# A change to a kernel

A Trainium2 kernel in raw Bass. Each change is traced through the code before it is run; then its result is given, and at the end why.

## The inputs

From the reference program:

~~~python
D_MODEL = 1024
BATCH = 1
SEQ = 256
DEPTH = 2
PLE_DIM = 256
N_MIXERS = 2
D_FF = 2816
FFN_HALF = 0.5
MLA_HEADS = 16
MLA_Q_RANK = 512
MLA_KV_RANK = 256
MLA_NOPE = 64
MLA_ROPE = 32
MLA_V = 64
ROPE_THETA = 10000.0
FOX_HEADS = 16
FOX_HEAD_DIM = 64
Q_BLOCK = 128
EPS = 1e-6
N_MLA_LAYERS = (DEPTH + N_MIXERS - 1) // N_MIXERS
N_FOX_LAYERS = DEPTH // N_MIXERS
DEPTH_2 = 1
CHUNK = 64
CONV_A_GROUPS = 8
CONV_A_GROUP_DIM = D_MODEL // 16
CONV_A_DIM = CONV_A_GROUPS * CONV_A_GROUP_DIM
CONV_A_WIDTH = 3
DN_HEADS = 4
DN_HEAD_DIM = D_MODEL // 8
DN_DIM = DN_HEADS * DN_HEAD_DIM
DN_CONV_WIDTH = 4
MIX_DIM = CONV_A_DIM + DN_DIM
IN_PROJ_DIM = 3 * CONV_A_DIM + 4 * DN_DIM + 2 * DN_HEADS
N_GROUPS = 4
EXPERTS_PER_GROUP = 8
N_EXPERTS = N_GROUPS * EXPERTS_PER_GROUP
TOP_K = 2
EXPERT_FF = D_MODEL // 2
MOE_BLOCK = 128
_drawn_inputs = setup_inputs
def setup_inputs(seed=0):
    out = dict(first_inputs(seed))
    for name, value in second_inputs(seed + 1).items():
        if name != "x":
            out[name + "_2"] = value
    return out
def setup_inputs(seed=0):
    import zlib
    import numpy as np
    out = dict(_drawn_inputs(seed))
    spreads = {}
    factors = {'dn_norm_g_2': 3.085, 'conv_a_norm_g_2': 2.703, 'ffn_norm_g_2': 2.696}
    for name, (base, spread) in spreads.items():
        noise = np.random.default_rng([zlib.crc32(name.encode()), seed]).standard_normal(out[name].shape)
        drawn = base * np.exp(spread * noise) if base else spread * noise
        out[name] = __import__('jax').numpy.asarray(drawn.astype(out[name].dtype))
    for name, factor in factors.items():
        out[name] = (out[name] * factor).astype(out[name].dtype)
    return out
~~~

## The kernel

This version passes the check below. Parts that the changes do not touch are left out, as marked.

~~~python
from contextlib import ExitStack
import numpy as np
import concourse.bass as bass
from concourse import mybir
P = 128
T = 256
D = 1024
KD = D // P
DEPTH = 2
FF = 2816
FFC = FF // P
PLE = 256
EPS = 1e-6
H = 16
QR, KVR, NOPE, ROPE, DV = 512, 256, 64, 32, 64
QK = NOPE + ROPE
# ... lines 17 to 55 left out
RING_KB, MOE_KB = CT * P * 4 // 1024, MCT * P * 4 // 1024
def dense_chunks_before(place):
    lo, hi = place * MOE_KB, (place + 1) * MOE_KB
    under = [j for j in range(RING) if j * RING_KB < hi and (j + 1) * RING_KB > lo]
# ... lines 60 to 100 left out
        self.eng, self.sem, self.n = eng, sem, 0
    def done(self, ins):
        self.n += 1
        ins.then_inc(self.sem, 1)
    def settled(self):
        self.eng.wait_ge(self.sem, self.n)
    def link(self, ins):
        self.done(ins)
        self.settled()
def two_block_kernel(nc, xT, pT, pos, par, weights, experts, out):
    with ExitStack() as ctx:
        def sb(name, shape, dt=F32):
            return ctx.enter_context(nc.sbuf_tensor("sb_" + name, shape, dt))
        def rounded_view(name, shape):
            with nc.sbuf_tensor("sb_" + name, shape, F32R) as view:
                return view
        def sem(name):
            return ctx.enter_context(nc.semaphore(name))
# ... lines 119 to 122 left out
        with nc.sbuf_tensor("sb_tokens", [P, 2, 2, H, QK], F32) as tokens:
# ... lines 124 to 133 left out
        lnv = sb("lnv", [P, 2, 2 * T])
# ... lines 135 to 144 left out
        eps_col = sb("eps_col", [P, 1])
# ... lines 146 to 151 left out
        v_tok = sb("v_tok", [P, 2, D])
# ... lines 153 to 163 left out
        q_lat = attn[:, 22 * P:22 * P + 2 * QR].rearrange("p (c n) -> p c n", c=2)
        kv_lat = attn[:, 22 * P + 2 * QR:22 * P + 2 * QR + 2 * KVR].rearrange("p (c n) -> p c n", c=2)
# ... lines 166 to 169 left out
        small = sb("small", [P, 512])
# ... lines 171 to 174 left out
        mix_r, lat_ss, pe_ss, lat_r, lat_scale = (small[:, i:i + n] for i, n in ((256, 2), (258, 4), (262, 2), (264, 4), (268, 4)))
        def head_stats(i):
            n = 8 if i < 2 else 4
            return [small[:, lo + 16 * i:lo + 16 * i + 2 * n].rearrange("p (c n) -> p c n", n=n) for lo in (280, 376)]
# ... lines 179 to 182 left out
        gated_slots = gate_rows[:, 2048:4096].rearrange("p (c s) -> p c s", c=2)
        slots_T = gate_rows[:, 4096:6144]
        gathered = gate_rows[:, 6144:7168].rearrange("p (k s) -> p k s", s=P)
        y_slots = gate_rows[:, 7168:8192]
        h_tok = v_tok
        dense_act = oT[:, 0:4, :]
        partial = sq[:, 0:4, :].rearrange("p a t -> p (a t)").rearrange("p (b n) -> p b n", b=2)
        qkv_pad = scratch[:, 0:12 * PADQ].rearrange("p (n t) -> p n t", t=PADQ)
        u_pad = scratch[:, 12 * PADQ:12 * PADQ + 4 * PADU].rearrange("p (n t) -> p n t", t=PADU)
        a_h = qT[:, 0:4, :]
        a_b = qT[:, 4:8, :]
        z_gate = qT[:, 8:12, :]
        y_a = qT[:, 12:16, :]
        qkv = kT[:, 0:12, :]
        convt = kT[:, 12:16, :]
        mixT = oT
        B = [ctx.enter_context(nc.psum_tensor(f"bank{i}", [P, 512], F32)) for i in range(8)]
        OUTB = B[4:8]
        def turned_part(part):
            return B[2 + part][:, :].rearrange("p (m s) -> p m s", s=P)[:, :, 0:CAP]
        par_in, x_in, p_in, pos_in = sem("par_in"), sem("x_in"), sem("p_in"), sem("pos_in")
        slot_in = [sem(f"slot_in{j}") for j in range(RING)]
        ring_free = sem("ring_free")
        moe_in = [sem(f"moe_in{j}") for j in range(MOE_RING)]
        moe_free = sem("moe_free")
        consts = sem("consts")
        pool_step = sem("pool_step")
        act_step = sem("act_step")
        dve_step = sem("dve_step")
        h_ready = sem("h_ready")
        norm_sq, norm_sum, norm_rstd, norm_out = sem("norm_sq"), sem("norm_sum"), sem("norm_rstd"), sem("norm_out")
        high_in, low_in, x_full, x_high, x_low, act_parts = (
            sem("high_in"), sem("low_in"), sem("x_full"), sem("x_high"), sem("x_low"), sem("act_parts"))
        gu_ready, sig_ready, glu_step, act_ready, acc_ready = (
            sem("gu_ready"), sem("sig_ready"), sem("glu_step"), sem("act_ready"), sem("acc_ready"))
# ... lines 218 to 225 stand in the diff
        turned, pt_ready, pv_done = sem("turned"), sem("pt_ready"), sem("pv_done")
        o_scaled, o_turned, o_ready = sem("o_scaled"), sem("o_turned"), sem("o_ready")
        qk_used, qk_padded, dec_rows = sem("qk_used"), sem("qk_padded"), sem("dec_rows")
        f_ready, f_abs, f_ln, logf_ready, dec_sum, dec_ready = (
            sem("f_ready"), sem("f_abs"), sem("f_ln"), sem("logf_ready"), sem("dec_sum"), sem("dec_ready"))
        ple_e = sem("ple_e")
        silu_in, silu_e, z_exp = sem("silu_in"), sem("silu_e"), sem("z_exp")
        ba_ready, ba_abs, ba_ln, bg_ready = sem("ba_ready"), sem("ba_abs"), sem("ba_ln"), sem("bg_ready")
        rows_ready, gdiff, gdecay, dn_qk, dn_ready = (
            sem("rows_ready"), sem("gdiff"), sem("gdecay"), sem("dn_qk"), sem("dn_ready"))
        tok_ready, tok_scaled = sem("tok_ready"), sem("tok_scaled")
        inv_p, inv_p_sb, inv_x, inv_done = sem("inv_p"), sem("inv_p_sb"), sem("inv_x"), sem("inv_done")
        dn_pe, dn_sb = sem("dn_pe"), sem("dn_sb")
        mix_ready = sem("mix_ready")
        rt_ready, rt_max, rt_exp, rt_gate, rt_rows, rt_free = (
            sem("rt_ready"), sem("rt_max"), sem("rt_exp"), sem("rt_gate"), sem("rt_rows"), sem("rt_free"))
        turn_h, h_tok_in, counted, slots_in, slots_turned, slots_T_in, peak_in = (
            sem("turn_h"), sem("h_tok_in"), sem("counted"), sem("slots_in"), sem("slots_turned"), sem("slots_T_in"),
            sem("peak_in"))
        gather_sum, gather_act, gather_dve = sem("gather_sum"), sem("gather_act"), sem("gather_dve")
        ex_gu, ex_exp, ex_step, ex_act, y_act, y_dve, ex_scatter, ex_added = (
            sem("ex_gu"), sem("ex_exp"), sem("ex_step"), sem("ex_act"), sem("y_act"), sem("y_dve"),
            sem("ex_scatter"), sem("ex_added"))
        part_in, ex_turned = [sem("part_in_gate"), sem("part_in_up")], sem("ex_turned")
        ex_down, dense_used = sem("ex_down"), sem("dense_used")
        out_done = sem("out_done")
        def col(name, i=0, n=1):
            return params[:, COL[name] + i:COL[name] + i + n]
        def rep(ap, n):
            return ap.rearrange("p (a t) -> p a t", a=1).to_broadcast([ap.shape[0], n, ap.shape[1]])
        silu_tmp = [v_tok[:, 0, :].rearrange("p (n t) -> p n t", t=T), v_tok[:, 1, :].rearrange("p (n t) -> p n t", t=T),
                    mixT[:, 4:8, :]]
        vflat = v_tok[:, :, :].rearrange("p a n -> p (a n)")
        DELTA = {
            "decay": sq[:, 0:4, :].rearrange("p a t -> p (a t)").rearrange("p (c t) -> p c t", t=P),
# ... lines 261 to 307 left out
        def _(pool):
            st = Steps(pool, pool_step)
            st.link(nc.gpsimd.memset(eps_col[:], EPS))
# ... lines 311 to 335 left out
            nc.gpsimd.memset(small[:, 511:512], 0.0).then_inc(consts, 1)
# ... lines 337 to 339 left out
            for odd, lo in ((0, 96), (1, 32)):
                nc.gpsimd.memset(kT[lo:lo + 1, odd:H:2, :], 1.0).then_inc(qk_padded, 1)
        @block.tensor
        def _(pe):
# ... lines 344 to 360 left out
            def split_tile(n, i, width=1):
                return high[:, n % HIGH, i * P:(i + width) * P], ring_lo[:, n % RING, i * P:(i + width) * P]
            def split_x(k, c0=0, c1=T):
                return x_hi[:, k, c0:c1], x_lo[:, k, c0:c1]
            class Tiles:
                def __init__(self, name, split=False):
                    self.at, self.i, self.name, self.split = PLAN[name], 0, name, split
                def next(self, c0=0, c1=P, width=1, hold=False):
                    n, i = self.at + self.i // CT, self.i % CT
                    if self.split:
                        if i == 0:
                            pe.wait_ge(low_in, SPLIT_AT[self.name] + self.i // CT + 1)
                        self.i += width
                        return split_tile(n, i, width)
                    if i == 0:
                        chunk_in(n)
                    self.i += width
                    return ring[:, n % RING, i * P + c0:(i + width - 1) * P + c1]
# ... lines 379 to 447 left out
            def attention(first, kq):
                for i in range(H + 5):
# ... lines 450 to 466 left out
                    if 3 <= i <= H + 2:
# ... lines 468 to 472 left out
                        lo = DV * (hd % 4)
                        mm(ob[:, lo:lo + DV], pT_sb[:, a % 2, 0:P], v0, True, True)
                        mm(ob[:, T + lo:T + lo + DV], pT_sb[:, a % 2, P:2 * P], v0, True, False)
                        mm(ob[:, T + lo:T + lo + DV], pT_sb[:, a % 2, 2 * P:3 * P], v1, False, True, pv_done)
# ... lines 477 to 507 left out
            def latent_cols(k, c0, c1):
                n = latents + k // 3
                return ring[:, n % RING, (k % 3) * D + c0:(k % 3) * D + c1]
            for k in range(KD):
                if k % 3 == 0:
                    chunk_in(latents + k // 3)
                pe.wait_ge(hg_ready, k + 1)
                for c in range(2):
                    mm(B[c][:, 0:KVR + ROPE], hn[:, k, c * P:(c + 1) * P], latent_cols(k, QR, QR + KVR + ROPE), k == 0,
                       k == KD - 1, lin_ready if k == KD - 1 else None)
            pe.wait_ge(mix_sq, 4)
            for c in range(2):
                for k in range(KD):
                    mm(B[3][:, c:c + 1], sq[:, k, c * P:(c + 1) * P], ones[:, 0:1], k == 0, k == KD - 1,
                       mix_sum if c and k == KD - 1 else None)
# ... lines 523 to 529 left out
            for k in range(KD):
# ... lines 531 to 533 left out
                for c in range(2):
                    mm(OUTB[2 + c][:, :], hn[:, k, c * P:(c + 1) * P], latent_cols(k, 0, QR), k == 0, k == KD - 1,
# ... lines 536 to 538 left out
            def token_units(lin, chunk, i, lat, nk, width):
                for c in range(2):
                    bank = bank_free(LIN[lin] + 2 * i + c)
                    for k in range(nk):
                        mm(bank[:, 0:width], oT[:, lat + k, c * P:(c + 1) * P],
                           ring[:, chunk % RING, (i % 2 * nk + k) * width:(i % 2 * nk + k + 1) * width], k == 0,
# ... lines 545 to 553 left out
            def turn_heads(which, first):
                for p in (first, first + 1):
                    pe.wait_ge(tok_normed, p // 4 + 1 if which else 2 + p // 2 + 1)
                    turn((3 if which else 11) + p, lambda j, c: tokens[:, which, c, 2 * p + j, :], QK)
# ... lines 558 to 577 left out
            attention(0, lambda i, q0, q1, k0, k1: (qT[0:QK, i, q0:q1], kT[0:QK, i, k0:k1]))
# ... lines 579 to 592 left out
            lf = [small[:, c * H:(c + 1) * H] for c in range(2)]
# ... lines 594 to 654 left out
            beta, glog = small[:, 0:8], small[:, 8:16]
# ... lines 656 to 747 left out
            def four_tiles(at, t, width=4):
                i = at + t // MCT
                return moe_ring[:, MOE_PLACE[i % MOE_RING], (t % MCT) * P:(t % MCT + width) * P]
# ... lines 751 to 875 left out
                        if not first:
                            pe.wait_ge(act_ready, base + (m + 1 - EC))
                            for o in range(KD):
                                end = o == KD - 1
                                mul(OUTB[o // 2][:, (o % 2) * T:(o % 2 + 1) * T], four_tiles(down0, 8 * m + o, 1),
                                    dense_act[:, m, :], start and m == 0 and o % 2 == 0,
                                    (moe_free if m == EC - 1 else dense_used) if end else None,
                                    (2 if last else 6) if m == EC - 1 else 1)
                            if m == EC - 1:
                                late[0] = 1
                    if first:
                        nc.tensor.matmul(B[2][:, 0:T], ident[:], hn[:, 0, :], start=True, stop=True,
                                         skip_group_check=True).then_inc(moe_free, 4)
                expert(0, 0, 0, first=True)
                expert(0, 1, 4, start=True)
                with pe.Fori(0, NE // 2 - 1) as r:
                    expert(r, 2, 10)
                    expert(r, 3, 16)
                    assert late[0]
                expert(NE // 2 - 1, 2, 10, last=True)
                late[0] = 0
                nc.tensor.transpose(B[0][:, 0:P], ident[:], ident[:]).then_inc(acc_ready, 1)
            assert owed[0] == 0
            pe.wait_ge(peak_in, 1)
            most = pe.value_load(peak[0:1, 0:1])
            with pe.If(most < CAP + 1):
                moe_gathered()
            with pe.Else():
                moe_dense()
            norm_sums("final", KD)
            assert owed[0] <= 1
        @block.scalar
        def _(act_e):
            st = Steps(act_e, act_step)
            def squares(name, src, nk, src_sem, counts):
                for i in range(nk // 2):
# ... lines 912 to 918 stand in the diff
                st.link(nc.scalar.activation(lnv[:, n % 2, 0:T], B[2][:, 0:T], ACT.Ln, bias=eps_col[:, 0:1], scale=1.0 / dim))
                nc.scalar.activation(rstd[:, n % 2, :], lnv[:, n % 2, 0:T], ACT.Exp, scale=-0.5).then_inc(norm_rstd, 1)
            def norm(name, src, nk, dim, src_sem, counts):
                squares(name, src, nk, src_sem, counts)
                root(name, dim)
            def updates(name):
                product = {"ffn2_0": "mla_o", "ffn2_1": "fox_o", "ffn_2": "mix_out"}.get(name)
                if product:
                    return lin_free, lambda i: LIN[product] + i + 1
                return h_ready, lambda i: H_AT[name] + i + 1
            def residual_norm(name):
                norm(name, h[:], KD, D, *updates(name))
            def head_norms(first, n, ready, src, parts, dim, done, before, root_parts=None):
                root_parts = root_parts or parts
                def square(i):
                    act_e.wait_ge(*ready(i))
                    if i >= 2:
                        act_e.wait_ge(hn_sum, first + i - 1)
                    nc.scalar.activation(sqh[0:parts, (first + i) % 2, :, :].rearrange("p a t -> p (a t)"), src(i),
                                         ACT.Square).then_inc(hn_sq, 1)
                square(0)
                square(1)
                for i in range(0, n, 2):
                    if i + 2 < n:
                        square(i + 2)
                    for j in (i, i + 1):
                        g = first + j
                        act_e.wait_ge(hn_sum, g + 1)
                        st.done(nc.scalar.activation(lnv[0:root_parts, g % 2, :], B[2 + g % 2][0:root_parts, :], ACT.Ln,
                                                     bias=eps_col[0:root_parts, 0:1], scale=1.0 / dim))
                    st.settled()
                    for j in (i, i + 1):
                        g = first + j
                        if before + j - 1 > 0:
                            act_e.wait_ge(done, before + j - 1)
                        nc.scalar.activation(rsh[0:root_parts, g % 2, :], lnv[0:root_parts, g % 2, :], ACT.Exp,
                                             scale=-0.5).then_inc(hn_rs, 1)
                    if i + 3 < n:
                        square(i + 3)
            def sigmoid(out, x, done):
                st.link(nc.scalar.activation(out, x, ACT.Exp, scale=-1.0))
                st.link(nc.scalar.activation(out, out, ACT.Ln, bias=ones[:, 0:1]))
                nc.scalar.activation(out, out, ACT.Exp, scale=-1.0).then_inc(done, 1)
# ... lines 962 to 966 left out
            def dense_ffn(name):
# ... lines 968 to 978 left out
                root(name, D)
# ... lines 980 to 984 left out
                def sigmoid_part(c, b, reg=0):
                    act_e.wait_ge(gu_ready, reg + (GU[name] + c + 1))
                    nc.scalar.activation(expg[:, b, :], B[b][:, 0:T], ACT.Exp, scale=-1.0).then_inc(sig_ready, 1)
# ... lines 988 to 997 left out
            def split_norm(name, base, after_split):
                high_part(base, wait=after_split)
                squares(name, h, KD, *updates(name))
                root(name, D)
                for k in range(KD):
                    act_e.wait_ge(norm_out, OUT_AT[name] + k + 1)
                    nc.scalar.activation(x_hi[:, k, :], oT[:, k, :], ACT.Copy).then_inc(x_high, 1)
            def highs(base, g, last, done=[1]):
                if g == 0:
                    done[0] = 1
                while done[0] <= min((16 * g + 15) // CT + 1, last):
                    high_part(base + done[0])
                    done[0] += 1
            def attention(first):
                for i in range(H + 5):
                    if i < H:
                        a = first + i
                        act_e.wait_ge(row_max, a + 1)
                        if i >= 2:
                            act_e.wait_ge(turned, a - 1)
                        for b, (c0, c1) in enumerate(((0, P), (P, 3 * P))):
                            ins = nc.scalar.activation(probs[:, a % 2, c0:c1], B[a % 2][:, c0:c1], ACT.Exp,
                                                       bias=nmax[:, a, b:b + 1], accum_out=psums[:, b, a:a + 1])
                        ins.then_inc(expd, 1)
                    if i >= 8 and i % 4 == 0:
                        four = (i - 8) // 4
                        act_e.wait_ge(o_turned, first // 4 + four + 1)
                        nc.scalar.activation(oT[:, 2 * four:2 * four + 2, :].rearrange("p a t -> p (a t)"),
                                             B[4 + four][:, :], ACT.Copy).then_inc(o_ready, 1)
            def ple(layer):
                name = f"ple_{layer}"
                residual_norm(name)
                for m in range(KD):
                    act_e.wait_ge(lin_ready, LIN[name] + m + 1)
                    if m >= 2:
                        act_e.wait_ge(lin_free, LIN[name] + m - 1)
                    nc.scalar.activation(expg[:, m % 2, :], OUTB[(LIN[name] + m) % 4][:, 0:T], ACT.Exp,
                                         scale=-1.0).then_inc(ple_e, 1)
            act_e.wait_ge(par_in, 16)
# ... lines 1037 to 1053 stand in the diff
                    ins = nc.scalar.activation(squared[:, 2 * i + c, 0:width], banks[c][:, 0:width], ACT.Square,
                                               scale=mix_r[:, c:c + 1], accum_out=lat_ss[:, 2 * i + c:2 * i + c + 1])
                st.link(ins)
                st.link(nc.scalar.activation(lnv[:, i, 8:10], lat_ss[:, 2 * i:2 * i + 2], ACT.Ln, bias=eps_col[:, 0:1],
                                             scale=1.0 / width))
                nc.scalar.activation(lat_r[:, 2 * i:2 * i + 2], lnv[:, i, 8:10], ACT.Exp, scale=-0.5).then_inc(lat_rstd, 1)
            def turned_out(t, dst, scale):
                act_e.wait_ge(tp_ready, t + 1)
                for j in range(len(scale)):
                    w = 2 * T // len(scale)
                    rows = dst.shape[0]
                    ins = nc.scalar.activation(dst[:, j * w:(j + 1) * w], B[t % 4][0:rows, j * w:(j + 1) * w], ACT.Copy,
                                               scale=scale[j][0:rows])
                ins.then_inc(tp_free, 1)
            def flat_rows(t, lo, n=2, rows=P):
                return t[0:rows, lo:lo + n, :].rearrange("p a t -> p (a t)")
            def heads_out(which, first):
                for p in (first, first + 1):
                    turned_out((3 if which else 11) + p, flat_rows(kT if which else qT, 2 * p, rows=QK),
                               [col("mla_kn") if which else gq[:, 0:1]])
            def head_squares(i):
                lin, n = ("mla_k", 512) if i < 2 else ("mla_q", 384)
                for c in range(2):
                    unit = LIN[lin] + 2 * (i if i < 2 else i - 2) + c
                    act_e.wait_ge(lin_ready, unit + 1)
                    if i >= 2:
                        act_e.wait_ge(head_ss, i - 1)
                    nc.scalar.activation(squared[:, 2 * (i % 2) + c, 0:n], OUTB[unit % 4][:, 0:n],
                                         ACT.Square).then_inc(head_sq, 1)
            def head_roots(i):
                ss, rs = head_stats(i)
                act_e.wait_ge(head_ss, i + 1)
                ln = lnv[:, i % 2, 16:16 + 2 * ss.shape[2]].rearrange("p (c n) -> p c n", c=2)
                st.link(nc.scalar.activation(ln, ss, ACT.Ln, bias=eps_col[:, 0:1], scale=1.0 / QK))
                nc.scalar.activation(rs, ln, ACT.Exp, scale=-0.5).then_inc(head_rs, 1)
            latent_norm(0, B[0:2], KVR)
            turned_out(0, flat_rows(oT, 4), [col("g_kv_lat", j) for j in range(2)])
            latent_norm(1, OUTB[2:4], QR)
# ... lines 1092 to 1115 left out
            st.link(nc.scalar.activation(small[:, 96:128], small[:, 64:96], ACT.Exp, scale=-1.0))
            nc.scalar.activation(small[:, 128:160], small[:, 96:128], ACT.Ln, bias=ones[:, 0:1]).then_inc(f_ln, 1)
# ... lines 1118 to 1139 left out
            st.done(nc.scalar.activation(small[:, 64:72], small[:, 32:40], ACT.Exp, scale=-1.0))
            st.done(nc.scalar.activation(small[:, 88:92], col("a_log", 0, 4), ACT.Exp))
            st.link(nc.scalar.activation(small[:, 72:80], small[:, 48:56], ACT.Exp, scale=-1.0))
            nc.scalar.activation(small[:, 80:88], small[:, 72:80], ACT.Ln, bias=ones[:, 0:1]).then_inc(ba_ln, 1)
# ... lines 1144 to 1168 left out
            st.done(nc.scalar.activation(DELTA["decay"], DELTA["decay"], ACT.Exp))
            st.done(nc.scalar.activation(DELTA["egrow"].rearrange("p c t -> p (c t)"), B[1][:, :], ACT.Exp))
            nc.scalar.activation(small[:, 144:160], small[:, 128:144], ACT.Exp).then_inc(gdecay, 1)
# ... lines 1172 to 1180 left out
            for i in range(2):
                act_e.wait_ge(rt_max, i + 1)
                c0, n, d0 = ((40, 4, 44), (200, 1, 201))[i]
                nc.scalar.activation(route[:, :, d0:d0 + n], route[:, :, c0:c0 + n], ACT.Exp).then_inc(rt_exp, 1)
# ... lines 1185 to 1188 left out
            def moe_gathered():
# ... lines 1190 to 1196 left out
                def gate_exp(r, x):
                    act_e.wait_ge(ex_turned, r * QUAD + x + 1)
                    nc.scalar.activation(expg[:, 0, 0:P].rearrange("p (m s) -> p m s", s=CAP), turned_part(0),
                                         ACT.Exp, scale=-1.0).then_inc(ex_exp, 1)
# ... lines 1201 to 1222 left out
            with act_e.Else():
                with act_e.Fori(0, NE * EC // 2) as r:
                    for j in range(2):
                        act_e.wait_ge(gu_ready, r * 2 + (GU["moe"] + j + 1))
                        nc.scalar.activation(expg[:, j, :], B[j][:, 0:T], ACT.Exp, scale=-1.0).then_inc(sig_ready, 1)
            residual_norm("final")
        @block.vector
        def _(dve):
# ... lines 1231 to 1250 left out
            def add_residual(bank, i, scale, inc):
                hh = h[:, 2 * i:2 * i + 2, :].rearrange("p a t -> p (a t)")
                ins = V.scalar_tensor_tensor(out=hh, in0=bank[:, :], scalar=scale, in1=hh, op0=ALU.mult, op1=ALU.add)
# ... lines 1254 to 1337 left out
            def ple(layer):
                name = f"ple_{layer}"
                norm_apply(name, h, KD, f"g_ple_{layer}", hn)
                for m in range(KD):
# ... lines 1342 to 1348 left out
                    ins = V.tensor_tensor(h[:, m, :], h[:, m, :], act[:, b, :], ALU.add)
                    if m % 2:
                        ins.then_inc(h_ready, 1)
            def rotate(x, c, s, a, b, out, inc=None):
                half = ROPE // 2
                lo, hi = (slice(None),) * (len(x.shape) - 1) + (slice(0, half),), (slice(None),) * (len(x.shape) - 1) + (slice(half, ROPE),)
                st.done(V.tensor_tensor(a, x, c, ALU.mult))
                st.done(V.tensor_tensor(b[lo], x[hi], s[lo], ALU.mult))
                st.link(V.tensor_tensor(b[hi], x[lo], s[hi], ALU.mult))
                ins = V.tensor_tensor(out, a, b, ALU.add)
                return ins
            dve.wait_ge(par_in, 16)
            dve.wait_ge(pos_in, 16)
            half = ROPE // 2
            ang, turns = trig[:, 2, :, :], trig[:, 3, :, :]
            pos_f = small[:, 400:402]
            st.link(V.tensor_copy(pos_f, posi))
            st.link(V.tensor_tensor(ang, pos_f.rearrange("p (c a) -> p c a", a=1).to_broadcast([P, 2, half]),
                                    rep(col("inv_freq", 0, half), 2), ALU.mult))
            st.link(V.tensor_scalar(turns, ang, 1.0 / TWO_PI, None, ALU.mult))
            st.link(V.tensor_scalar_add(turns, turns, ROUND))
            st.link(V.tensor_scalar_add(turns, turns, -ROUND))
            for part in (PI2_A, PI2_B, PI2_C):
                st.link(V.scalar_tensor_tensor(out=ang, in0=turns, scalar=-part, in1=ang, op0=ALU.mult, op1=ALU.add))
            st.link(V.tensor_scalar(ang, ang, 3.1415925, -3.1415925, ALU.min, ALU.max))
            st.done(V.tensor_copy(trig[:, 0, :, :], ang))
            V.tensor_scalar(trig[:, 1, :, :], ang, 0.5, None, ALU.mult).then_inc(rope_arg, 1)
            st.done(V.tensor_scalar(gq[:, 0:1], col("mla_qn"), float(QK) ** -0.5, None, ALU.mult))
            st.done(V.tensor_scalar(gq[:, 1:2], col("fox_qn"), 0.125, None, ALU.mult))
            dve.wait_ge(x_in, 16)
            dense_ffn("ffn1_0")
            dve.wait_ge(rope_sin, 1)
            sin, cos = trig[:, 0, :, :], trig[:, 1, :, :]
            st.link(V.tensor_tensor(cos, cos, cos, ALU.mult))
            st.link(V.tensor_scalar(cos, cos, -2.0, 1.0, ALU.mult, ALU.add))
            for which, gain in enumerate(("rope_q", "rope_k")):
                for i in range(2):
                    g = [rep(col(gain, half * j, half), 2) for j in (i, 1 - i)]
                    st.done(V.tensor_tensor(turn_c[:, which, :, half * i:half * (i + 1)], cos, g[0], ALU.mult))
                    st.done(V.scalar_tensor_tensor(out=turn_s[:, which, :, half * i:half * (i + 1)], in0=sin,
                                                   scalar=(-1.0, 1.0)[i], in1=g[1], op0=ALU.mult, op1=ALU.mult))
# ... lines 1390 to 1397 stand in the diff
                V.tensor_scalar(pe_tok[:, 0, c, :], B[c][:, KVR:KVR + ROPE], mix_r[:, c:c + 1], None,
                                ALU.mult).then_inc(lin_free, 1)
            dve.wait_ge(lin_free, LIN["mla_in"] + 2)
            own = rope_t[:, 0, :, 0, :]
            for c in range(2):
                st.link(V.tensor_tensor(own[:, c, :], pe_tok[:, 0, c, :], pe_tok[:, 0, c, :], ALU.mult))
                st.link(V.tensor_reduce(pe_ss[:, c:c + 1], own[:, c, :], AXX, ALU.add))
# ... lines 1405 to 1410 stand in the diff
                                ALU.mult).then_inc(lin_free, 1)
            def over(x, n):
                return x.rearrange("p c (a f) -> p c a f", a=1).to_broadcast([P, 2, n, ROPE])
            for i in range(6):
                is_k = i < 2
                part, n, w = (i, 8, NOPE) if is_k else (i - 2, 4, QK)
                unit = LIN["mla_k" if is_k else "mla_q"] + 2 * part
                mine = tokens[:, 1 if is_k else 0, :, n * part:n * part + n, :]
                ss, rs = head_stats(i)
                for c in range(2):
                    dve.wait_ge(head_sq, 2 * i + c + 1)
                    ins = V.tensor_reduce(ss[:, c, :], squared[:, 2 * (i % 2) + c, 0:n * w].rearrange("p (h e) -> p h e", e=w),
                                          AXX, ALU.add)
                if is_k:
# ... lines 1425 to 1431 stand in the diff
                                    ALU.mult).then_inc(lin_free, 1)
                rope = mine[:, :, :, NOPE:QK]
                if is_k:
                    V.tensor_tensor(rope, over(pe_tok[:, 1, :, :], n),
                                    rs.rearrange("p c (h a) -> p c h a", a=1).to_broadcast([P, 2, n, ROPE]),
                                    ALU.mult).then_inc(tok_normed, 1)
                else:
                    dve.wait_ge(lin_free, unit + 2)
                    rotate(rope, over(turn_c[:, 0, :, :], n), over(turn_s[:, 0, :, :], n), rope_t[:, 0, :, :, :],
                           rope_t[:, 1, :, :, :], rope).then_inc(tok_normed, 1)
            def copy_values(lin, halfway=None):
                for g in range(4):
                    if g == 2 and halfway:
                        halfway()
                    dve.wait_ge(lin_ready, LIN[lin] + g + 1)
                    half, c = g // 2, g % 2
                    V.tensor_copy(v_tok[:, c, half * 512:(half + 1) * 512],
                                  OUTB[(LIN[lin] + g) % 4][:, :]).then_inc(lin_free, 1)
            copy_values("mla_v")
            attention(0)
            out_product("mla_o")
            dense_ffn("ffn2_0")
            ple(0)
            dense_ffn("ffn1_1")
            low_part("fox_qk", 0)
            split_norm("mix_1")
            dve.wait_ge(f_ready, 1)
            zf = small[:, 32:64]
            st.link(V.tensor_tensor(zf.rearrange("p (c n) -> p c n", n=H),
                                    B[3][:, 0:2 * H].rearrange("p (c n) -> p c n", n=H),
                                    rep(col("b_f", 0, H), 2), ALU.add))
            V.scalar_tensor_tensor(out=small[:, 64:96], in0=zf, scalar=-1.0, in1=zf, op0=ALU.mult,
                                   op1=ALU.max).then_inc(f_abs, 1)
            dve.wait_ge(f_ln, 1)
            V.scalar_tensor_tensor(out=small[:, 0:32], in0=zf, scalar=0.0, in1=small[:, 128:160], op0=ALU.min,
                                   op1=ALU.subtract).then_inc(logf_ready, 1)
# ... lines 1468 to 1472 left out
            for g in range(8):
# ... lines 1474 to 1480 left out
                for odd in range(2):
                    lo, hi = 64 * odd, 64 * odd + 64
                    heads = (qT if g < 4 else kT)[lo:hi, 4 * (g % 4) + odd:4 * (g % 4) + 4:2, :]
                    ins = V.scalar_tensor_tensor(out=heads, in0=bank[lo:hi, :].rearrange("p (a t) -> p a t", t=T),
                                                 scalar=(gq[:, 1:2] if g < 4 else col("fox_kn"))[lo:hi],
                                                 in1=rsh[lo:hi, gi % 2, :].rearrange("p (a t) -> p a t", t=T),
# ... lines 1487 to 1501 left out
            def s3(lo):
                return small[:, lo:lo + 8].rearrange("p (c n) -> p c n", n=4)
            st.done(V.tensor_copy(s3(32), ba[:, :, 0:4]))
            st.link(V.tensor_tensor(s3(40), ba[:, :, 4:8], rep(col("dt_bias", 0, 4), 2), ALU.add))
            V.scalar_tensor_tensor(out=small[:, 48:56], in0=small[:, 40:48], scalar=-1.0, in1=small[:, 40:48], op0=ALU.mult,
                                   op1=ALU.max).then_inc(ba_abs, 1)
            dve.wait_ge(ba_ln, 1)
            st.done(V.tensor_scalar_add(small[:, 64:72], small[:, 64:72], 1.0))
            st.link(V.scalar_tensor_tensor(out=small[:, 56:64], in0=small[:, 40:48], scalar=0.0, in1=small[:, 80:88],
                                           op0=ALU.max, op1=ALU.add))
            st.done(V.reciprocal(small[:, 0:8], small[:, 64:72]))
            st.link(V.tensor_tensor(s3(8), s3(56), rep(small[:, 88:92], 2), ALU.mult))
            V.tensor_scalar(small[:, 8:16], small[:, 8:16], -1.0, None, ALU.mult).then_inc(bg_ready, 1)
# ... lines 1515 to 1521 left out
            for tap in range(1, 3):
                st.settled()
                for n in range(4):
                    st.done(V.scalar_tensor_tensor(out=y_a[:, n, :], in0=u_pad[:, n, tap:tap + T],
                                                   scalar=col("conv_a_w", 4 * tap + n), in1=y_a[:, n, :],
                                                   op0=ALU.mult, op1=ALU.add))
# ... lines 1528 to 1540 left out
            for part in range(3):
# ... lines 1542 to 1545 left out
                for tap in range(1, 4):
# ... lines 1547 to 1549 left out
                    for n in tiles:
                        ins = V.scalar_tensor_tensor(out=qkv[:, n, :], in0=qkv_pad[:, n, tap:tap + T],
                                                     scalar=col("dn_conv_w", 12 * tap + n), in1=qkv[:, n, :],
                                                     op0=ALU.mult, op1=ALU.add)
# ... lines 1554 to 1580 left out
            st.link(V.tensor_copy(small[:, 128:136], B[4][:, 0:8]))
            for ch in range(8):
                st.done(V.tensor_scalar(decay[:, ch, :], B[ch // 4][:, (ch % 4) * P:(ch % 4 + 1) * P],
                                        small[:, 128 + ch:129 + ch], 0.0, ALU.subtract, ALU.min))
            V.tensor_tensor(small[:, 136:144], B[4][:, 8:16], small[:, 128:136], ALU.subtract).then_inc(gdiff, 1)
# ... lines 1586 to 1592 left out
            st.done(V.scalar_tensor_tensor(out=small[:, 160:168], in0=small[:, 0:8], scalar=-1.0,
                                           in1=small[:, 144:152], op0=ALU.mult, op1=ALU.mult))
# ... lines 1595 to 1608 left out
            for ch in range(8):
                st.done(V.tensor_scalar(vb[:, ch, :], B[ch // 4][:, (ch % 4) * P:(ch % 4 + 1) * P],
                                        small[:, ch:ch + 1], None, ALU.mult))
            for hd in range(4):
                ins = V.tensor_scalar(kd[:, hd, :], B[2][:, hd * P:(hd + 1) * P], small[:, 152 + hd:153 + hd], None,
# ... lines 1614 to 1640 left out
            for hd in range(4):
                ins = V.scalar_tensor_tensor(out=vb[:, 4 + hd, :], in0=B[3][:, hd * P:(hd + 1) * P],
                                             scalar=small[:, 164 + hd:165 + hd], in1=vb[:, 4 + hd, :], op0=ALU.mult,
                                             op1=ALU.add)
# ... lines 1645 to 1660 left out
            def R(lo, n):
                return route[:, :, lo:lo + n]
            def wide(lo, n):
                return R(lo, 1).to_broadcast([P, 2, n])
            def both(x):
                return x.rearrange("p (a t) -> p a t", a=1).to_broadcast([P, 2, x.shape[1]])
# ... lines 1667 to 1679 left out
            st.link(V.tensor_scalar(R(52, 4), R(48, 4), -1.0, -NEG, ALU.add, ALU.mult))
            for c in range(2):
                g3 = [route[:, c, lo:lo + 4].rearrange("p (g a) -> p g a", a=1).to_broadcast([P, NG, EPG])
                      for lo in (48, 52)]
# ... lines 1684 to 1686 left out
                st.link(V.tensor_tensor(ml, ml, g3[1], ALU.add))
            first_best(64, 32, 192, 96, 128)
            st.link(V.scalar_tensor_tensor(out=R(224, 32), in0=R(128, 32), scalar=2.0 * NEG, in1=R(64, 32),
                                           op0=ALU.mult, op1=ALU.add))
# ... lines 1691 to 1693 left out
            st.link(V.tensor_reduce(R(202, 1), R(44, 4), AXX, ALU.add))
# ... lines 1695 to 1698 left out
            st.done(V.tensor_tensor(R(320, 32), R(128, 32), R(160, 32), ALU.add))
            st.done(V.tensor_tensor(R(64, 32), R(128, 32), wide(204, 32), ALU.mult))
            st.link(V.tensor_tensor(R(96, 32), R(160, 32), wide(205, 32), ALU.mult))
            V.tensor_tensor(R(288, 32), R(64, 32), R(96, 32), ALU.add).then_inc(rt_gate, 1)
            dve.wait_ge(counted, 1)
            st.link(V.tensor_reduce(small[:, 0:1], B[3][:, 2 * NE:3 * NE], AXX, ALU.max))
            V.tensor_copy(peak[:], small[:, 0:1]).then_inc(peak_in, 1)
# ... lines 1706 to 1708 left out
            st.link(V.tensor_scalar(R(0, 32), R(0, 32), -1.0, CAP + 1.0, ALU.mult, ALU.add))
            def moe_gathered():
                def of_expert(lo, c):
                    return route[:, c, lo:lo + NE].rearrange("p (e a) -> p e a", a=1).to_broadcast([P, NE, CAP])
# ... lines 1713 to 1789 left out
def _tiles(w):
    k, m = w.shape
    return w.reshape(k // P, P, m // P, P).transpose(2, 0, 1, 3).reshape(-1, P, P)
def _chunks(tiles):
    n = len(tiles)
    c = chunks_of(n)
    if c * CT > n:
        tiles = np.concatenate([tiles, np.zeros((c * CT - n, P, P), tiles.dtype)])
    return np.ascontiguousarray(tiles.reshape(c, CT, P, P).transpose(0, 2, 1, 3)).reshape(c, P, CT * P)
def _gated(w_gate, w_up, w_down, n):
    gate, up = _tiles(w_gate).reshape(n, KD, P, P), _tiles(w_up).reshape(n, KD, P, P)
    down = w_down.reshape(n, P, KD, P).transpose(0, 2, 1, 3)
    none = np.zeros((1, KD, P, P), gate.dtype)
    parts = [np.concatenate([gate, none]), np.concatenate([up, none]), np.concatenate([none, down])]
    return _chunks(np.concatenate(parts, axis=1).reshape(-1, P, P))
def _wide(w):
    k = w.shape[0]
    return w.reshape(k // P, P, 2, 4, P).transpose(2, 0, 3, 1, 4).reshape(-1, P, P)
def kernel(**inputs):
    import concourse.bacc as bacc
    from concourse.bass_utils import run_bass_kernel_spmd
    a = {k: np.asarray(v) for k, v in inputs.items()}
# ... lines 1812 to 1814 left out
    def ple(layer):
        gate = _tiles(a["ple_w_gate"][layer]).reshape(KD, KD, P, P)
        proj = _tiles(a["ple_w_proj"][layer]).reshape(KD, 2, P, P)
        return _chunks(np.concatenate([gate, proj], axis=1).reshape(-1, P, P))
    w = a["mla_w_in"][0]
    latents = np.zeros((9, P, D), w.dtype)
    latents[:KD, :, :QR + KVR + ROPE] = w.reshape(KD, P, -1)
    mla_in = latents.reshape(3, 3, P, D).transpose(0, 2, 1, 3).reshape(3, P, CT * P)
    def by_slices(w, slices, per):
        k, m = w.shape
        w = w.reshape(k // P, P, slices // per, per, m // slices).transpose(2, 1, 3, 0, 4).reshape(slices // per, P, -1)
        none = np.zeros((slices // per, P, CT * P - w.shape[2]), w.dtype)
        return np.ascontiguousarray(np.concatenate([w, none], axis=2))
    mla_q = by_slices(a["mla_w_uq"][0], 4, 2)
    ukv = a["mla_w_ukv"][0].reshape(KVR, H, NOPE + DV)
    mla_k, mla_v = (by_slices(ukv[:, :, lo:lo + 64].reshape(KVR, -1), 2, 2) for lo in (0, NOPE))
# ... lines 1831 to 1833 left out
    mix_in = np.concatenate([w2[:, 512 * i:512 * (i + 1)] for i in order], axis=1)
    def rows_of(w):
        e, k, m = w.shape
        return w.reshape(e, k // P, P, m // P, P).transpose(0, 1, 3, 2, 4)
    gate_up = np.concatenate([rows_of(a["w_gate_2"][0]), rows_of(a["w_up_2"][0])], axis=2).reshape(NE, 4, MCT, P, P)
# ... lines 1839 to 1843 left out
    experts = np.ascontiguousarray(np.concatenate(parts).transpose(0, 2, 1, 3)).reshape(MOE_CHUNKS, P, MCT * P)
    weights = np.concatenate([
# ... lines 1846 to 1849 left out
    assert weights.shape[0] == N_CHUNKS
    def cols(v):
        return v.reshape(-1, P).T
    def nope(v):
        return np.concatenate([v[:NOPE], np.ones(P - NOPE, v.dtype)])[:, None]
    def rows(v):
        return np.broadcast_to(v[None, :], (P, len(v)))
# ... lines 1857 to 1859 left out
    f32 = np.float32
    half = ROPE // 2
    inv = (f32(10000.0) ** (-np.arange(0, ROPE, 2, dtype=f32) / f32(ROPE))).astype(f32)
    values = {
# ... lines 1864 to 1866 left out
        "fox_qn": np.concatenate([a["fox_g_qn"][0]] * 2)[:, None],
        "fox_kn": np.concatenate([a["fox_g_kn"][0]] * 2)[:, None],
        "g_mix2": cols(a["mix_norm_g_2"][0]),
        "conv_a_w": np.concatenate([cols(a["conv_a_w_2"][0, j]) for j in range(3)], axis=1),
        "conv_a_g": cols(a["conv_a_norm_g_2"][0]),
        "dn_conv_w": np.concatenate([cols(a["dn_conv_w_2"][0, j]) for j in range(4)], axis=1),
# ... lines 1873 to 1877 left out
        "w_router": packed(np.concatenate([a["router_group_w_2"][0], a["router_expert_w_2"][0]], axis=1)),
        "first_wins": np.broadcast_to(np.arange(32, 0, -1, dtype=f32)[None, :], (P, 32)),
# ... lines 1880 to 1883 left out
    par = np.ascontiguousarray(np.concatenate([values[n] for n, _ in PARAMS], axis=1).astype(f32))
    def feature_major(x):
        return np.ascontiguousarray(x.T.reshape(-1, P, T).transpose(1, 0, 2))
    arrays = {
        "xT": feature_major(a["x"][0]),
        "pT": np.ascontiguousarray(np.concatenate([feature_major(a["p"][i, 0]) for i in range(DEPTH)], axis=1)),
        "pos": np.ascontiguousarray(a["positions"].reshape(2, P).T),
# ... lines 1891 to 1893 left out
    aps = [nc.dram_tensor(n, v.shape, mybir.dt.from_np(v.dtype), kind="ExternalInput").ap() for n, v in arrays.items()]
# ... lines 1895 to 1897 left out
    y = np.asarray(r.results[0]["outT"])
    return np.ascontiguousarray(y.transpose(1, 0, 2).reshape(D, T).T)[None]
~~~

## The check

Each version is built for the chip and then run in the instruction-level simulator with its race detector on. The run must end, and the outputs must be finite and agree with the reference within bounds. A version can fail by a data race, a semaphore race, a deadlock, NaN or inf, wrong values, a read of memory that it has not written, or a refusal by the build. The simulator fills memory that was never written with NaN and refuses most reads of bytes that still belong to an earlier tile.

## Change 1, to the kernel above

~~~diff
--- before.py
+++ after.py
@@ -218,8 +218,8 @@
         lin_ready, lin_free = sem("lin_ready"), sem("lin_free")
         hn_src, hn_sq, hn_sum, hn_rs, hn_done = sem("hn_src"), sem("hn_sq"), sem("hn_sum"), sem("hn_rs"), sem("hn_done")
         rope_arg, rope_sin = sem("rope_arg"), sem("rope_sin")
-        hg_ready, mix_sq, mix_sum, mix_rstd, lat_rstd = (
-            sem("hg_ready"), sem("mix_sq"), sem("mix_sum"), sem("mix_rstd"), sem("lat_rstd"))
+        hg_ready, mix_sq, mix_sum, mix_rstd, mix_sharp, lat_rstd = (
+            sem("hg_ready"), sem("mix_sq"), sem("mix_sum"), sem("mix_rstd"), sem("mix_sharp"), sem("lat_rstd"))
         head_sq, head_ss, head_rs, tok_normed = sem("head_sq"), sem("head_ss"), sem("head_rs"), sem("tok_normed")
         tp_ready, tp_free = sem("tp_ready"), sem("tp_free")
         scores, row_max, expd = sem("scores"), sem("row_max"), sem("expd")
@@ -912,7 +912,7 @@
                     act_e.wait_ge(src_sem, counts(i))
                     nc.scalar.activation(sq[:, 2 * i:2 * i + 2, :], src[:, 2 * i:2 * i + 2, :],
                                          ACT.Square).then_inc(norm_sq, 1)
-                nc.scalar.activation(small[:, 510:511], eps_col[:, 0:1], ACT.Ln)
+                nc.scalar.preload_act_table_set("natural_log")
             def root(name, dim):
                 n = NORM[name]
                 act_e.wait_ge(norm_sum, n + 1)
@@ -1037,17 +1037,16 @@
             act_e.wait_ge(consts, 1)
             dense_ffn("ffn1_0")
             act_e.wait_ge(consts, 2)
+            nc.scalar.preload_act_table_set("natural_log_exp_and_others")
             for i in range(KD // 2):
                 act_e.wait_ge(h_ready, H_AT["mix_0"] + i + 1)
                 for k in (2 * i, 2 * i + 1):
                     nc.scalar.activation(hn[:, k, :], h[:, k, :], ACT.Copy, scale=col("g_mix_0", k)).then_inc(hg_ready, 1)
                 nc.scalar.activation(sq[:, 2 * i:2 * i + 2, :], h[:, 2 * i:2 * i + 2, :], ACT.Square).then_inc(mix_sq, 1)
-            nc.scalar.activation(small[:, 510:511], eps_col[:, 0:1], ACT.Ln)
             act_e.wait_ge(mix_sum, 1)
             st.link(nc.scalar.activation(lnv[:, 0, 0:2], B[3][:, 0:2], ACT.Ln, bias=eps_col[:, 0:1], scale=1.0 / D))
-            ins = nc.scalar.activation(mix_r, lnv[:, 0, 0:2], ACT.Exp, scale=-0.5)
-            ins.then_inc(mix_rstd, 1)
-            act_e.wait_ge(mix_rstd, 1)
+            nc.scalar.activation(mix_r, lnv[:, 0, 0:2], ACT.Exp, scale=-0.5).then_inc(mix_rstd, 1)
+            act_e.wait_ge(mix_sharp, 1)
             def latent_norm(i, banks, width):
                 act_e.wait_ge(lin_ready, LIN["mla_in"] + 2 * i + 2)
                 for c in range(2):
@@ -1390,8 +1389,27 @@
             dve.wait_ge(consts, 2)
             V.tensor_copy(mask_r[:], mask)
             st.link(V.tensor_copy(ident_r[:], ident[:]))
+            def mean_square(ss, width):
+                shape = ss.shape
+                v, t = (small[:, lo:lo + int(np.prod(shape[1:]))] for lo in (404, 424))
+                if len(shape) == 3:
+                    v, t = (x.rearrange("p (c n) -> p c n", c=shape[1]) for x in (v, t))
+                st.done(V.tensor_scalar(v, ss, 1.0 / width, EPS, ALU.mult, ALU.add))
+                return v, t
+            def sharpened(r, v, t):
+                st.link(V.tensor_tensor(t, r, r, ALU.mult))
+                st.link(V.tensor_tensor(t, t, v, ALU.mult))
+                st.link(V.tensor_scalar(t, t, -0.5, 1.5, ALU.mult, ALU.add))
+                return V.tensor_tensor(r, r, t, ALU.mult)
+            dve.wait_ge(mix_sum, 1)
+            v, t = mean_square(B[3][:, 0:2], D)
             dve.wait_ge(mix_rstd, 1)
+            ins = sharpened(mix_r, v, t)
+            ins.then_inc(mix_sharp, 1)
+            dve.wait_ge(mix_sharp, 1)
             dve.wait_ge(lat_rstd, 1)
+            v, t = mean_square(lat_ss[:, 0:2], KVR)
+            st.link(sharpened(lat_r[:, 0:2], v, t))
             st.link(V.tensor_tensor(lat_scale[:, 0:2], mix_r, lat_r[:, 0:2], ALU.mult))
             for c in range(2):
                 V.tensor_scalar(kv_lat[:, c, :], B[c][:, 0:KVR], lat_scale[:, c:c + 1], None, ALU.mult)
@@ -1405,6 +1423,8 @@
             st.link(rotate(pe_tok[:, 0, :, :], turn_c[:, 1, :, :], turn_s[:, 1, :, :], own, rope_t[:, 1, :, 0, :],
                            pe_tok[:, 1, :, :]))
             dve.wait_ge(lat_rstd, 2)
+            v, t = mean_square(lat_ss[:, 2:4], QR)
+            st.link(sharpened(lat_r[:, 2:4], v, t))
             st.link(V.tensor_tensor(lat_scale[:, 2:4], mix_r, lat_r[:, 2:4], ALU.mult))
             for c in range(2):
                 V.tensor_scalar(q_lat[:, c, :], OUTB[2 + c][:, :], lat_scale[:, 2 + c:3 + c], None,
@@ -1425,7 +1445,10 @@
                     st.link(ins)
                     ins = V.tensor_tensor(ss, ss, pe_ss.rearrange("p (c a) -> p c a", a=1).to_broadcast([P, 2, n]), ALU.add)
                 ins.then_inc(head_ss, 1)
+                dve.wait_ge(head_ss, i + 1)
+                v, t = mean_square(ss, QK)
                 dve.wait_ge(head_rs, i + 1)
+                st.link(sharpened(rs, v, t))
                 for c in range(2):
                     V.tensor_tensor(mine[:, c, :, 0:w], OUTB[(unit + c) % 4][:, 0:n * w].rearrange("p (h e) -> p h e", e=w),
                                     rs[:, c, :].rearrange("p (h a) -> p h a", a=1).to_broadcast([P, n, w]),
~~~

### Trace

1. The hunks, in order.
 - Semaphores: one new name, `mix_sharp`.
 - `squares`: the dummy Ln into `small[:, 510:511]` becomes `preload_act_table_set("natural_log")`.
 - ScalarE, mix section: a preload is added, a dummy Ln dropped, and the self-wait on `mix_rstd` becomes a wait on `mix_sharp`.
 - VectorE: helpers `mean_square` and `sharpened` are added, with scratch `v` starting at `small` column 404 and `t` at column 424. They are used on `mix_r` (source `B[3][:, 0:2]`) and on `lat_r[:, 0:2]`.
 - VectorE: the same on `lat_r[:, 2:4]`, source `lat_ss[:, 2:4]`.
 - VectorE, six-part head loop: a wait on `head_ss`, then `mean_square(ss, QK)`, then the old wait on `head_rs`, then `sharpened(rs, v, t)`.

2. Does dropping the dummy Ln lose data? Column 510 was only a dummy output in the printed lines. The printed memset of column 511 is a different byte. Ln and Exp follow in `root`. The Trainium skill's page on ScalarE's activation LUTs says the back end places a table load before every activation that needs one. It also names `natural_log_exp_and_others` as holding both functions. It does not list a set called "natural_log", so whether that string is accepted stays open; no printed line refuses it.

3. Is `mix_sharp` balanced? VectorE executes `ins.then_inc(mix_sharp, 1)` once; ScalarE and VectorE each wait for 1. VectorE's inputs are `mix_sum`, from TensorE's last B[3] matmul (c=1, k=7), and `mix_rstd`, from ScalarE's Exp. ScalarE does not need `mix_sharp` before it increments `mix_rstd`, so there is no cycle. ScalarE's `latent_norm` reads `mix_r` only after `mix_sharp`, which covers VectorE's in-place write and the previous own-write visibility. This closes.

4. Who reads B[3] now? ScalarE: `act_e.wait_ge(mix_sum, 1)`, then Ln of `B[3][:, 0:2]`. VectorE: `dve.wait_ge(mix_sum, 1)`, then `mean_square(B[3][:, 0:2], D)`. Both are released by the same increment and nothing orders one read against the other; `mix_rstd` is waited for only after VectorE's read is issued. Both cover all four quadrants of one bank. The Trainium skill's page on PSUM counts two different engines on one bank × quadrant as a collision, reads against reads included. So this is an unordered bank access. Whether the simulator's detector reports read against read is not shown.

5. Chains inside the helpers. `mean_square` ends with `st.done`, so step count n rises by 1. `sharpened` starts with `st.link(t = r*r)`, whose `settled` waits for the full n, so `v` is complete before `t*v`. Each following operation is linked. The final multiply is linked by the `lat_r` and `rs` callers. Operands are fp32 in SBUF, apart from the one PSUM input; immediates are legal for `tensor_scalar`. Shapes: [P,2] for the first three calls. For heads, `ss` is [P,2,n], and `np.prod` gives 16 or 8, rearranged with c=2. These match.

6. Latent calls: `lat_r` occupies 264..267 and `lat_ss` 258..261. With two values, `v` is 404..405 and `t` is 424..425. Position scratch `pos_f` at 400..401 is disjoint. `lat_rstd` 1 and 2 order ScalarE's writes of the respective halves before VectorE's in-place update. `lat_ss` is complete because the Exp that signals follows `st.link(ins)`. These close.

7. Head columns, from `lo + 16 * i : lo + 16 * i + 2 * n` with lo 280 and 376:
 - i=0, n=8: ss 280..295, rs 376..391.
 - i=1, n=8: ss 296..311, rs 392..407.
 - i=2, n=4: ss 312..319, rs 408..415.
 - i=3: ss 328..335, rs 424..431.
 - i=4: rs 440..447. i=5: rs 456..463.
 Scratch for n=8: `v` 404..419, `t` 424..439. For n=4: `v` 404..411, `t` 424..431.

8. Trip i=0: `v` 404..419 and `t` 424..439 against rs 376..391. Disjoint. Could ScalarE's `head_roots(1)` already write rs 392..407 under this `v`? It waits for `head_ss` 2, incremented by VectorE in trip 1, after trip 0's linked `sharpened` has completed. Ordered.

9. Trip i=1: VectorE increments `head_ss` to 2, waits for 2, and issues the write of `v`, 404..419. ScalarE in `head_roots(1)` runs `act_e.wait_ge(head_ss, i + 1)`, also 2, then Ln, then Exp into `rs`, 392..407, and only then raises `head_rs`. VectorE's wait `dve.wait_ge(head_rs, i + 1)` stands after the `v` write is issued. Columns 404..407 are therefore written by both engines with no edge in either direction. Does VectorE's later wait help? It orders the reads in `sharpened` after the Exp, not the `v` write against the Exp. Nor does ScalarE wait for `st`'s `dve_step` in `head_roots`. This is a write-write race on SBUF.

10. The values are spoiled too. If Exp lands last, the first four elements of `v` hold reciprocal roots; if `v` lands last, the last four of `rs` hold mean squares. Neither order gives correct sharpening.

11. Trip i=2: `v` 404..411 against rs 408..415, the same unordered pair at 408..411. Trip i=3: `t` 424..431 is exactly `rs`. Here `t = r*r` comes after `head_rs` 4, so it is ordered, but it destroys `r`; the last multiply then gives the square of the correction factor in place of r times it. Wrong on every schedule. Trips 4 and 5: rs 440..447 and 456..463 are clear of scratch.

12. Remaining: the added `head_ss` wait for i+1 is met by VectorE's own increment just before it, so it cannot block. It also makes `ss` visible to `mean_square`. ScalarE's read of `ss` alongside is read against read in SBUF, harmless.

13. Weighing: the unordered accesses come first in time, at the B[3] reads and, firmly, at the i=1 overlap of 404..407 between VectorE's `v` and ScalarE's `rs`. That missing edge holds on every schedule, so a race detector should report it during the MLA section. The wrong values of trips 1 to 3 would show only later at the output comparison. The forecast is a failure by data race, with wrong values as the next most likely report.

Verdict before the run: it fails with a data race (chance of passing: 3 in 100).

### Result

The version failed with a data race.

~~~text
PsumBankConflict: PSUM bank conflict (core 0): Activation READ(bank3) and the earlier DVE READ(bank3) both use PSUM bank 3, partitions 0-31, and nothing orders them: the earlier instruction is DVE instruction #201 and engine Activation is only synchronized with DVE instructions through #188.
Prior Instruction I-7779 : DVE TensorScalarPtr wait:S[mix_sum]>=1 out=[dt.float32@sb_small_set+404:[[512, 128], [1, 2]]] in=[dt.float32@bank3_set:[[512, 128], [1, 2]], 0.0009765625, 0.000001] op0=AluOpType.mult reverse0=False op1=AluOpType.add reverse1=False apply_transpose=False is_tensor_scalar_addr=False is_scalar_tensor_tensor=False is_tensor_tensor_scan=False negate_second_output=False  update:S[dve_step]++1
Current Instruction I-6515 : ACT Activation wait:S[mix_sum]>=1 out=[dt.float32@sb_lnv_set:[[1024, 128], [1, 2]]] in=[dt.float32@bank3_set:[[512, 128], [1, 2]], dt.float32@sb_eps_col_set:[[1, 128], [1, 1]], 0.0009765625, 0] func=ActivationFunctionType.Ln  update:S[act_step]++1
~~~

## Trying a fix

Step 4 found it: I-7779 is VectorE's `mean_square(B[3][:, 0:2], D)`, I-6515 ScalarE's Ln, both released by `mix_sum`. Waiting for `mix_rstd` first orders the reads. Steps 9 to 11's scratch overlap needs columns clear of `head_stats`, which ends at 463: 464..479 and 480..495.

~~~diff
--- before.py
+++ after.py
@@ -1392,5 +1392,5 @@
             def mean_square(ss, width):
                 shape = ss.shape
-                v, t = (small[:, lo:lo + int(np.prod(shape[1:]))] for lo in (404, 424))
+                v, t = (small[:, lo:lo + int(np.prod(shape[1:]))] for lo in (464, 480))
                 if len(shape) == 3:
                     v, t = (x.rearrange("p (c n) -> p c n", c=shape[1]) for x in (v, t))
@@ -1402,7 +1402,6 @@
                 st.link(V.tensor_scalar(t, t, -0.5, 1.5, ALU.mult, ALU.add))
                 return V.tensor_tensor(r, r, t, ALU.mult)
-            dve.wait_ge(mix_sum, 1)
+            dve.wait_ge(mix_rstd, 1)
             v, t = mean_square(B[3][:, 0:2], D)
-            dve.wait_ge(mix_rstd, 1)
             ins = sharpened(mix_r, v, t)
             ins.then_inc(mix_sharp, 1)
~~~

ScalarE's Ln is linked before the Exp that raises `mix_rstd`, so VectorE's bank 3 read follows it, and no cycle arises. The new scratch meets no printed range of `small` and stays below 510. Risks are an unprinted user of columns 464..495 and TensorE's next write to bank 3, which likely waits for later VectorE work. Both look small. Chance of passing: 88 in 100.

The patched version passed the check.

The pass confirms that both moves together satisfy the detector and the value bounds; neither hunk was tested alone, and the patched version was not run on a chip. It is a cure that keeps the whole sharpening. It gives up only starting VectorE's mean square before ScalarE's Exp has finished. In the head loop, moving `mean_square` behind the `head_rs` wait would not do: `t` would still cover `rs` at i=3.

## Why change 1 failed

Two engines may not be on one PSUM bank and quadrant unordered, reads included; the message and the Trainium skill's PSUM page both state it. Before the change, the printed lines of this section had no VectorE read of `B[3]`. On a chip, by the same page, overlapping reads by the two engines raise `PSUM_COLLISION` and mostly return wrong data; whether these short reads overlap was not tried.

The scratch overlap has its own rule: SBUF columns that one engine writes and another reads or writes need an edge, and a scratch write may not cover a value that is still needed.

The trace in hindsight. The forecast of a data race was right, and step 4 decided it. Its doubt whether the detector reports read against read is settled: it does. Step 2's doubt about the "natural_log" string is settled for the build, since the kernel was built and simulated.

Steps 9 and 11 named a second fault, and the recounted columns agree. It was not reported, and no run shows its effect alone; the patched version lacks it. Step 13 called the i=1 overlap the firmer case, but the bank conflict that it listed first is what was reported.

To carry over. When a change gives a second engine a read of a PSUM bank, check that a wait orders it against every other engine's access to that bank and quadrant, reads included; one semaphore that releases both does not. When it adds scratch columns to a shared buffer, compute their range against each trip's slices.
